# A change to a kernel

A Trainium2 kernel in Tile. Each change is traced through the code before it is run; then its result is given, and at the end why.

## The inputs

From the reference program:

~~~python
D_MODEL = 1024
BATCH = 1
SEQ = 512
DEPTH = 1
D_CONV = 1024
CONV_K = 31
D_RNN = 1280
LRU_HEADS = 16
LRU_BLOCK = D_RNN // LRU_HEADS
LRU_CONV_K = 4
LRU_C = 8.0
D_FF = ((int(math.ceil(8 * D_MODEL / 3)) + 255) // 256) * 256
IN_SPLITS = (2 * D_CONV, D_RNN, D_RNN, D_MODEL, D_MODEL)
D_IN = sum(IN_SPLITS)
EPS = 1e-6
kernel_name = "hybrid_conformer_conv_rglru_gated_block"
_drawn_inputs = setup_inputs
def setup_inputs(seed: int = 0) -> dict:
    key = jax.random.key(seed)
    ks = jax.random.split(key, 32)
    f32 = jnp.float32
    L = DEPTH
    def nrm(k, shape, fan_in, scale=1.0):
        return jax.random.normal(k, shape, f32) * (scale * fan_in ** -0.5)
    def small(k, shape, s=0.02):
        return jax.random.normal(k, shape, f32) * s
    x = jax.random.normal(ks[0], (BATCH, SEQ, D_MODEL), f32)
    a0 = jax.random.uniform(ks[16], (L, D_RNN), f32, 0.9, 0.999)
    lru_lambda = jnp.log(a0) - jnp.log1p(-a0)
    return {
        "x": x,
        "norm1_g": 1.0 + small(ks[1], (L, D_MODEL)),
        "w_in": nrm(ks[2], (L, D_MODEL, D_IN), D_MODEL),
        "b_in": small(ks[3], (L, D_IN)),
        "conv_dw_w": nrm(ks[4], (L, CONV_K, D_CONV), CONV_K),
        "conv_dw_b": small(ks[5], (L, D_CONV)),
        "conv_ln_g": 1.0 + small(ks[6], (L, D_CONV)),
        "conv_ln_b": small(ks[7], (L, D_CONV)),
        "conv_w_out": nrm(ks[8], (L, D_CONV, D_MODEL), D_CONV),
        "conv_b_out": small(ks[9], (L, D_MODEL)),
        "lru_conv_w": nrm(ks[10], (L, LRU_CONV_K, D_RNN), LRU_CONV_K),
        "lru_conv_b": small(ks[11], (L, D_RNN)),
        "lru_wa": nrm(ks[12], (L, LRU_HEADS, LRU_BLOCK, LRU_BLOCK), LRU_BLOCK),
        "lru_ba": small(ks[13], (L, D_RNN)),
        "lru_wx": nrm(ks[14], (L, LRU_HEADS, LRU_BLOCK, LRU_BLOCK), LRU_BLOCK),
        "lru_bx": small(ks[15], (L, D_RNN)),
        "lru_lambda": lru_lambda,
        "lru_w_out": nrm(ks[17], (L, D_RNN, D_MODEL), D_RNN),
        "w_mix_out": nrm(ks[18], (L, D_MODEL, D_MODEL), D_MODEL),
        "norm2_g": 1.0 + small(ks[19], (L, D_MODEL)),
        "ffn_w1": nrm(ks[20], (L, D_MODEL, D_FF), D_MODEL),
        "ffn_w3": nrm(ks[21], (L, D_MODEL, D_FF), D_MODEL),
        "ffn_w2": nrm(ks[22], (L, D_FF, D_MODEL), D_FF),
        "norm_f_g": 1.0 + small(ks[23], (D_MODEL,)),
    }
def setup_inputs(seed=0):
    import zlib
    import numpy as np
    out = dict(_drawn_inputs(seed))
    spreads = {}
    factors = {'norm1_g': 5.179,
     'b_in': 2.971,
     'conv_dw_b': 16.362,
     'conv_ln_g': 40.078,
     'conv_ln_b': 42.212,
     'conv_b_out': 30.379,
     'lru_conv_b': 11.073,
     'lru_ba': 41.321,
     'lru_bx': 35.742,
     'norm2_g': 16.303,
     'norm_f_g': 24.489}
    for name, (base, spread) in spreads.items():
        noise = np.random.default_rng([zlib.crc32(name.encode()), seed]).standard_normal(out[name].shape)
        drawn = base * np.exp(spread * noise) if base else spread * noise
        out[name] = __import__('jax').numpy.asarray(drawn.astype(out[name].dtype))
    for name, factor in factors.items():
        out[name] = (out[name] * factor).astype(out[name].dtype)
    return out
~~~

## The kernel

This version passes the check below.

~~~python
from contextlib import ExitStack
import concourse.bass as bass
import concourse.tile as tile
from concourse import mybir
from concourse.masks import make_identity
from concourse._compat import with_exitstack
F32 = mybir.dt.float32
F32R = mybir.dt.float32r
AF = mybir.ActivationFunctionType
ALU = mybir.AluOpType
P = 128
T = 512
D = 1024
DC = 1024
DR = 1280
DF = 2816
KC = 31
KL = 4
EPS = 1e-6
LRU_C = 8.0
NH, HB = 16, 80
NT = T // P
ND = D // P
NR = DR // P
NF = DF // P
SLOTS, SHORT, GATES = 59, 5, 6
RAW = 6
HL = 5
AHEAD = 4
WARM = 12
FEW, MANY = 32, 112
LAG = 12
PLAIN, FIRST = 0, (1, 2)
EARLY_SUMS, SUMS_AHEAD = 4, 3
SUMS_AT, SUMS_STEP, SUMS_LAG = 4, 3, 2
ROWS = [
    ("norm1_g", 8), ("b_in", 52), ("conv_dw_b", 8), ("conv_ln_g", 8), ("conv_ln_b", 8),
    ("conv_b_out", 8), ("lru_conv_b", 10), ("lru_ba", 10), ("lru_bx", 10),
    ("lru_lambda", 10), ("norm2_g", 8), ("lru_conv_w", 40),
    ("conv_dw_w", 248),
]
def gate_pieces():
    out = []
    for j in range(5):
        lo, hi = P * j, P * (j + 1)
        heads = range(lo // HB, (hi - 1) // HB + 1)
        main, runs, blocks, at = [], [], [], 0
        for h in heads:
            c0, c1 = max(lo, HB * h), min(hi, HB * (h + 1))
            main.append((c0 - lo, c1 - c0, c0 - lo, c1 - c0, h, c0 - HB * h, c0 - HB * h))
            for r0, r1 in ((HB * h, c0), (c1, HB * (h + 1))):
                if r1 > r0:
                    assert r0 // P == (r1 - 1) // P
                    runs.append((at, r1 - r0, r0 // P, r0 % P))
                    blocks.append((at, r1 - r0, c0 - lo, c1 - c0, h, r0 - HB * h, c0 - HB * h))
                    at += r1 - r0
        assert at == (112 if j % 2 else FEW)
        out.append((main, runs, blocks))
    return out
@with_exitstack
def tile_block(ctx, tc, a, out):
    nc = tc.nc
    pool = lambda name, bufs, **k: ctx.enter_context(tc.tile_pool(name=name, bufs=bufs, **k))
    consts = pool("consts", 1)
    raws = pool("raws", RAW)
    hls = pool("hls", HL)
    psum = pool("psum", 6, space=bass.MemoryType.PSUM)
    psum2 = pool("psum2", 2, space=bass.MemoryType.PSUM)
    def tiles(tag, bufs):
        p_ = pool(tag, bufs)
        return lambda name, dtype=F32: p_.tile([P, T], dtype, tag=tag, name=name)
    longt, shortt, gatet = tiles("long", SLOTS), tiles("short", SHORT), tiles("gate", GATES)
    def pairt(name, dtype=F32R):
        return longt(f"{name}h", dtype), longt(f"{name}l", dtype)
    def bank(name):
        return psum.tile([P, T], F32, tag="mm", name=name)
    def bank2(name):
        return psum2.tile([P, T], F32, tag="cv", name=name)
    vec, act, pe, pool_e = nc.vector, nc.scalar, nc.tensor, nc.gpsimd
    newest = {}
    def sub(eng, o, x, y):
        return eng.tensor_tensor(out=o, in0=x, in1=y, op=ALU.subtract)
    def split_to(h, l, full, eng, copy=act.copy):
        copy(h, full)
        last = sub(eng, l, full, h.bitcast(F32))
        if eng is pool_e:
            newest["sub"] = last.ins
        return h, l
    def split(name, full, eng, p_=None, copy=act.copy):
        p_ = p_ or pairt(name)
        return split_to(*p_, full, eng, copy)
    chunks = []
    held = {}
    emitted = [0]
    def wchunk(key, src, kt, cols, where="hl", lo=pool_e, after=None):
        chunks.append((key, src, kt, cols, where, lo, after))
    def emit_chunk():
        key, src, kt, cols, where, lo, after = chunks[emitted[0]]
        emitted[0] += 1
        n = kt * cols
        if where == "made":
            raw = src()
        else:
            raw = raws.tile([P, 1024], F32, tag="raw", name=f"raw_{key}")
        rv = raw[:, :n]
        if where == "made":
            pass
        elif callable(src):
            src(raw)
        else:
            newest["load"] = nc.sync.dma_start(rv.rearrange("p (k n) -> p k n", k=kt), src).ins
        if where != "long":
            hl = hls.tile([P, 2, 1024], F32R, tag="hl", name=f"hl_{key}")
            h, l = split_to(hl[:, 0, :n], hl[:, 1, :n], rv, lo)
            if after:
                after(rv, h)
            held[key] = (h.rearrange("p (k n) -> p k n", k=kt), l.rearrange("p (k n) -> p k n", k=kt))
        else:
            held[key] = [
                split_to(longt(f"{key}h{i}", F32R), longt(f"{key}l{i}", F32R), rv[:, i * T : (i + 1) * T], lo)
                for i in range(2)
            ]
    def emit_to(n):
        while emitted[0] < min(len(chunks), n):
            emit_chunk()
    def weights(key, ahead=AHEAD):
        i = next(i for i, c in enumerate(chunks) if c[0] == key)
        emit_to(i + 1 + ahead)
        return held.pop(key)
    w_in = a["w_in"][0].rearrange("(k p) n -> p k n", p=P)
    def w_in_chunk(m):
        wchunk(f"in{m}", w_in[:, :, m * P : (m + 1) * P], ND, P)
    GLU, RX, RG, GA, GB = 0, 16, 26, 36, 44
    pieces = gate_pieces()
    gate_view = lambda v: v.rearrange("p (g e n) -> p g e n", g=2, e=2)
    def gate_chunk(j):
        main, runs, blocks = pieces[j % 5]
        def load(raw):
            pool_e.memset(raw[:, :512], 0.0)
            v = gate_view(raw[:, :512])
            for gi, name in enumerate(("lru_wa", "lru_wx")):
                for ei, blk in ((0, main), (1, blocks)):
                    for r, nr, c, ncol, h, hr, hc in blk:
                        nc.sync.dma_start(v[r : r + nr, gi, ei, c : c + ncol], a[name][0, h + 8 * (j // 5), hr : hr + nr, hc : hc + ncol])
        def below(rv, h):
            if j % 5 % 2 == 0:
                x, y_ = (gate_view(v)[:, :, 1, :] for v in (rv, h))
                vec.tensor_copy(y_[FEW : 2 * FEW], x[:FEW])
                sub(pool_e, y_[2 * FEW : 3 * FEW], x[:FEW], y_[:FEW].bitcast(F32))
        wchunk(f"gate{j}", load, 1, 512, after=below)
    ORDER = """u0 u1 rx0 rx1 gb0 rx2 u2 g0 rx3 gb1 g1 u3 rx4 g2 gb2 r0 r1 u4 g3 rx5 rg0 g4 rx6 rg1 u5 r2 r3 g5 rx7
        gb3 rg2 rx8 g6 rg3 u6 r4 r5 g7 rx9 gb4 rg4 u7 g8 r6 r7 rg5 gb5 g9 rg6 gb6 r8 r9 rg7 gb7 ga0 rg8 ga1 rg9
        ga2 ga3 ga4 ga5 ga6 ga7""".split()
    ORDER = [(t.rstrip("0123456789"), int(t.lstrip("abcdefghijklmnopqrstuvwxyz"))) for t in ORDER]
    for kind, j in ORDER:
        if kind == "g":
            gate_chunk(j)
        elif kind == "u":
            w_in_chunk(GLU + j)
            w_in_chunk(GLU + 8 + j)
        elif kind != "r":
            w_in_chunk({"rx": RX, "rg": RG, "gb": GB, "ga": GA}[kind] + j)
    lru_out = a["lru_w_out"][0].rearrange("(k p) n -> p k n", p=P)
    for j in range(8):
        for hf in range(2):
            wchunk(f"lo{j}_{hf}", lru_out[:, 5 * hf : 5 * hf + 5, j * P : (j + 1) * P], 5, P, lo=vec)
    conv_out = a["conv_w_out"][0].rearrange("(k p) n -> p k n", p=P)
    for j in [0, 4, 1, 5, 2, 6, 3, 7]:
        wchunk(f"co{j}", conv_out[:, :, j * P : (j + 1) * P], ND, P, lo=vec)
    dram = ctx.enter_context(tc.tile_pool(name="dram", bufs=1, space=bass.MemoryType.DRAM))
    class Quartered:
        def __init__(self, name, w, kh, lo, parts=()):
            self.name, self.w, self.kh = name, w, kh
            self.parts = {n: [None] * kh for n in parts}
            kept = [n for n in ("t2", "t1", "t4", "t3") if n not in parts]
            self.sums = [dram.tile([P, len(kept) * T], F32, tag=f"{name}s_{k}", name=f"{name}s_{k}") for k in range(kh)]
            self.at = {}
            def quarter(n, k):
                if n[0] == "t":
                    return self.sums_at(n, k)
                i, h = int(n[1]) - 1, int(n[2]) - 1
                return w[:, k + kh * i, h * T : (h + 1) * T]
            def chunk(key, of):
                def load(raw_t):
                    for i, q in enumerate(of):
                        nc.sync.dma_start(raw_t[:, i * T : (i + 1) * T], quarter(*q))
                for i, q in enumerate(of):
                    self.at[q] = (f"{name}{key}", i)
                wchunk(f"{name}{key}", load, len(of), T, lo=lo)
            for p_ in (("b11", "t1", "b21"), ("t2", "t3", "b22"), ("t4",)):
                p_ = [n for n in p_ if n not in parts]
                for k in range(kh):
                    if len(p_) % 2 and k % 2 == 0:
                        chunk(f"{p_[-1]}_{k}", [(p_[-1], i) for i in (k, k + 1) if i < kh])
                    if len(p_) > 1:
                        chunk(f"{p_[0]}_{k}", [(n, k) for n in p_[:2]])
        def sums_at(self, n, k, c0=0, c1=T):
            at = T * [n_ for n_ in ("t2", "t1", "t4", "t3") if n_ not in self.parts].index(n)
            return self.sums[k][:, at + c0 : at + c1]
        def order(self):
            return [j for k in range(self.kh) for j in (k, k + self.kh)]
        def get(self, k, *names, ahead=AHEAD):
            out = []
            for n in names:
                if n in self.parts:
                    out.append(self.parts[n][k])
                    continue
                key, i = self.at[n, k]
                if key not in self.loaded:
                    self.loaded[key] = weights(key, ahead)
                h, l = self.loaded[key]
                out.append((h[:, i, :], l[:, i, :]))
            return out
        loaded = {}
        def make_sums(self, k):
            q = [raws.tile([P, 1024], F32, tag="raw", name=f"{self.name}ws{k}_{i}") for i in range(2)]
            for i, v in enumerate(q):
                nc.sync.dma_start(v, self.w[:, k + self.kh * i, :])
            (q11, q12), (q21, q22) = ((v[:, :T], v[:, T:]) for v in q)
            sub(vec, q22, q22, q12)
            sub(vec, q12, q12, q11)
            vec.tensor_tensor(out=q11, in0=q22, in1=q11, op=ALU.add)
            sub(vec, q21, q21, q11)
            for n, v in (("t1", q12), ("t2", q11), ("t3", q22), ("t4", q21)):
                if n in self.parts:
                    self.parts[n][k] = split(f"{self.name}{n}{k}", v, vec)
                else:
                    nc.sync.dma_start(self.sums_at(n, k), v)
    mixq = Quartered("mx", a["w_mix_out"][0].rearrange("(k p) n -> p k n", p=P), ND // 2, vec, ("t1", "t4"))
    w1 = a["ffn_w1"][0].rearrange("(k p) n -> p k n", p=P)
    w3 = a["ffn_w3"][0].rearrange("(k p) n -> p k n", p=P)
    KF = NF // 2
    def f_quarter(n, k, w_, c0, c1):
        c, j = 4 * (int(n[1]) - 1), k + KF * (int(n[2]) - 1)
        return w_[:, c + c0 : c + c1, j * P : (j + 1) * P]
    f_raw = {}
    def f_load(n, k):
        raw = raws.tile([P, 1024], F32, tag="raw", name=f"raw_f{n}_{k}")
        for i, w_ in enumerate((w1, w3)):
            nc.sync.dma_start(raw[:, i * T : (i + 1) * T].rearrange("p (k n) -> p k n", k=4), f_quarter(n, k, w_, 0, 4))
        f_raw[n, k] = raw
        return raw
    def f_sums(k):
        q11, q12, q21, q22 = (f_raw[n, k] for n in ("b11", "b12", "b21", "b22"))
        sub(pool_e, q22, q22, q12)
        sub(pool_e, q12, q12, q11)
        pool_e.tensor_tensor(out=q11, in0=q22, in1=q11, op=ALU.add)
        sub(pool_e, q21, q21, q11)
        for n, v in (("t1", q12), ("t2", q11), ("t3", q22), ("t4", q21)):
            f_raw[n, k] = v
    def f_chunk(n, k):
        def source():
            if n[0] == "t":
                return f_raw[n, k]
            if n == "b22":
                f_load("b12", k)
            return f_load(n, k)
        wchunk(f"f{n}_{k}", source, 8, P, "made", vec, (lambda rv, h: f_sums(k)) if n == "b22" else None)
    def plain_chunks(k):
        for j in (k, k + KF):
            wchunk(f"f1_{j}", w1[:, :, j * P : (j + 1) * P], ND, P, lo=vec)
            wchunk(f"f3_{j}", w3[:, :, j * P : (j + 1) * P], ND, P, lo=vec)
    for k in FIRST:
        f_chunk("b11", k)
        f_chunk("b21", k)
    plain_chunks(PLAIN)
    for k in range(KF):
        if k != PLAIN:
            for n in ("b22", "t2", "t1", "t3", "t4") if k in FIRST else ("b11", "b21", "b22", "t2", "t1", "t3", "t4"):
                f_chunk(n, k)
    outq = Quartered("o", a["ffn_w2"][0].rearrange("(k p) n -> p k n", p=P), NF // 2, vec)
    def make_out_sums():
        todo = [(k, c) for k in range(KF) for c in (0, 256)]
        sums_due = []
        n = 0
        while todo or sums_due:
            if sums_due and n >= sums_due[0][0]:
                sums_due.pop(0)[1]()
            if todo and n >= SUMS_AT and (n - SUMS_AT) % SUMS_STEP == 0:
                k, c = todo.pop(0)
                raw = raws.tile([P, 1024], F32, tag="raw", name=f"ows{k}_{c}")
                with tc.issue_after(newest["load"]):
                    for i in range(2):
                        nc.sync.dma_start(
                            raw[:, 512 * i : 512 * i + 512].rearrange("p (h n) -> p h n", h=2),
                            outq.w[:, k + KF * i, :].rearrange("p (h n) -> p h n", h=2)[:, :, c : c + 256],
                        )
                def sums(raw=raw, k=k, c=c):
                    q11, q12, q21, q22 = (raw[:, 256 * m : 256 * m + 256] for m in range(4))
                    with tc.issue_after(newest["sub"]):
                        sub(pool_e, q22, q22, q12)
                        sub(pool_e, q12, q12, q11)
                        pool_e.tensor_tensor(out=q11, in0=q22, in1=q11, op=ALU.add)
                        sub(pool_e, q21, q21, q11)
                        pool_e.dma_start(
                            outq.sums[k][:, :].rearrange("p (m n) -> p m n", m=4)[:, :, c : c + 256],
                            raw.rearrange("p (m n) -> p m n", m=4),
                        )
                sums_due.append((n + SUMS_LAG, sums))
            n += 1
            yield
    x2_kept = [[dram.tile([P, T], F32, tag=f"x2k{t}{h}", name=f"x2k{t}{h}") for h in range(2)] for t in range(NT)]
    n_rows = sum(n for _, n in ROWS)
    n_first = ROWS[0][1] + ROWS[1][1]
    par = consts.tile([P, n_rows], F32, name="par")
    row_at = lambda c: (0, c) if c < n_first else (1 + (c - n_first) // P, (c - n_first) % P)
    at, col, parts = 0, {}, []
    for name, n in ROWS:
        col[name] = at
        src = a[name]
        src = src.rearrange("l k (c p) -> (l k c) p", p=P) if len(src.shape) == 3 else src.rearrange("l (c p) -> (l c) p", p=P)
        done = 0
        while done < n:
            m = min(n - done, P - row_at(at + done)[1])
            parts.append((at + done, m, src[done : done + m, :]))
            done += m
        at += n
    rowt = [longt(f"rows{b}") for b in range(row_at(n_rows - 1)[0] + 1)]
    def load_rows(i):
        lo, m, src = parts[i]
        b, r = row_at(lo)
        nc.sync.dma_start(rowt[b][r : r + m, :P], src)
    x_nat = a["x"].rearrange("b (t p) d -> p (b t) d", p=P)
    xt = [[longt(f"x{t}{h}") for h in range(2)] for t in range(NT)]
    def load_x(t):
        for h in range(2):
            nc.sync.dma_start(xt[t][h], x_nat[:, t, h * T : (h + 1) * T])
    eps_t = consts.tile([P, 1], F32, name="eps_t")
    vec.memset(eps_t, EPS)
    warm = consts.tile([P, 1], F32, name="warm")
    act.activation(warm, eps_t, AF.Sqrt)
    ident = consts.tile([P, P], F32, name="ident")
    make_identity(nc, ident)
    ones = consts.tile([P, P], F32, name="ones")
    vec.memset(ones, 1.0)
    onesr = consts.tile([P, P], F32R, name="onesr")
    act.copy(onesr, ones)
    wp = bank2("warm")
    for _ in range(WARM):
        pe.matmul(wp[:, :P], ones, ones, start=True, stop=True)
    first = [i for i, (lo, _, _) in enumerate(parts) if lo < n_first]
    load_x(0)
    load_x(1)
    for i in first:
        load_rows(i)
    def rows_turned(c0, c1):
        pt = bank2(f"par_ps{c0}")
        for c in range(c0, c1, P):
            m = min(P, c1 - c)
            pe.transpose(pt[:, c - c0 : c - c0 + m], rowt[row_at(c)[0]][:m, :P], ident[:m, :m])
        vec.tensor_copy(par[:, c0:c1], pt[:, : c1 - c0])
    def pc(name, i):
        return par[:, col[name] + i : col[name] + i + 1]
    def mm3(ps, ws, xs, lo_last=False):
        n = 3 * len(ws)
        i = 0
        three = [((wh, xh), (wh, xl), (wl, xh)) for (wh, wl), (xh, xl) in zip(ws, xs)]
        if lo_last:
            three = [q[:2] for q in three] + [q[2:] for q in three]
        for l, r in (q for qs in three for q in qs):
            pe.matmul(ps, l, r, start=i == 0, stop=i == n - 1)
            i += 1
    def w_tiles(key, kt, ahead=AHEAD):
        h, l = weights(key, ahead)
        return [(h[:, k, :], l[:, k, :]) for k in range(kt)]
    stats = consts.tile([P, 3 * NT, 3], F32, name="stats")
    n_stats = [0]
    def rstd_begin(half, junk):
        i = n_stats[0]
        n_stats[0] += 1
        ss, r = stats[:, i, :2], stats[:, i, 2:3]
        act.activation(junk, half, AF.Square, accum_out=ss[:, 0:1])
        vec.tensor_scalar(out=ss[:, 0:1], in0=ss[:, 0:1], scalar1=1.0 / D, scalar2=EPS, op0=ALU.mult, op1=ALU.add)
        return ss, r
    def rstd_end(begun, half, junk):
        ss, r = begun
        act.activation(junk, half, AF.Square, accum_out=ss[:, 1:2])
        act.activation(r, ss[:, 1:2], AF.Sqrt, scale=1.0 / D, bias=ss[:, 0:1])
        vec.reciprocal(r, r)
        return r
    def rstd_of(halves, junk, between=None):
        begun = rstd_begin(halves[0], junk[0])
        if between:
            between()
        return rstd_end(begun, halves[1], junk[1])
    def turn_half(name, rows, gname, dest, hf, bk, some=range(ND)):
        cs = slice(hf * 256, hf * 256 + 256)
        for c in some:
            ps = bk[c % len(bk)](f"{name}{hf}{c}")
            for t in range(2):
                src = rows[2 * hf + t][c // 4][:, (c % 4) * P : (c % 4 + 1) * P]
                pe.transpose(ps[:, t * P : (t + 1) * P], src, ident)
            g = pc(gname, c)
            h, l = (v[:, cs] for v in dest[c])
            act.activation(h, ps[:, :256], AF.Copy, scale=g)
            last = vec.scalar_tensor_tensor(out=l, in0=ps[:, :256], scalar=g, in1=h.bitcast(F32), op0=ALU.mult, op1=ALU.subtract)
        return last.ins
    def parts_of(pair_tiles, cs=slice(0, T)):
        return [(h[:, cs], l[:, cs]) for h, l in pair_tiles]
    h1p = [pairt(f"h1{c}") for c in range(ND)]
    def norm1_rows(t):
        junk = [shortt(f"n1j{t}{h}") for h in range(2)]
        r = rstd_of(xt[t], junk)
        for h in range(2):
            vec.tensor_scalar(out=xt[t][h], in0=xt[t][h], scalar1=r, scalar2=None, op0=ALU.mult)
    HALVES = [slice(0, 256), slice(256, 512)]
    EARLY = 2
    EARLY_IN = [(GLU + j + 8 * o) for j in range(EARLY) for o in range(2)]
    early = []
    def early_mm(i, hf):
        m = EARLY_IN[i]
        if hf == 0:
            early.append((m, w_tiles(f"in{m}", ND, 0), bank(f"z{m}")))
        _, ws, ps = early[i]
        mm3(ps[:, HALVES[hf]], ws, parts_of(h1p, HALVES[hf]), lo_last=hf == 0)
    ET = mybir.EngineType
    with tc.manual_schedule(engines={ET.PE, ET.Activation, ET.DVE, ET.SP}):
        norm1_rows(0)
        norm1_rows(1)
        rows_turned(0, n_first)
        emit_to(1)
        turn_half("tx", xt, "norm1_g", h1p, 0, [bank, bank, bank, bank2])
        emit_to(2)
        load_x(2)
        load_x(3)
        norm1_rows(2)
        norm1_rows(3)
        emit_to(3)
        for i in range(len(parts)):
            if i not in first:
                load_rows(i)
        early_mm(0, 0)
        early_mm(1, 0)
        turn_half("tx", xt, "norm1_g", h1p, 1, [bank2, bank, bank])
        emit_to(4)
        early_mm(2, 0)
        early_mm(3, 0)
        rows_turned(n_first, n_rows)
        for i in range(4):
            early_mm(i, 1)
    h1 = parts_of(h1p)
    lam = par[:, col["lru_lambda"] : col["lru_lambda"] + NR]
    sm = consts.tile([P, 6, NR], F32, name="sm")
    ab, e, s, s2, po, c4 = (sm[:, i, :] for i in range(6))
    vec.tensor_scalar(out=e, in0=lam, scalar1=-1.0, scalar2=None, op0=ALU.mult)
    vec.tensor_tensor(out=ab, in0=lam, in1=e, op=ALU.max)
    vec.tensor_scalar(out=c4, in0=e, scalar1=0.0, scalar2=None, op0=ALU.max)
    act.activation(e, ab, AF.Exp, scale=-1.0)
    vec.tensor_scalar(out=s, in0=e, scalar1=2.0, scalar2=None, op0=ALU.add)
    vec.reciprocal(s, s)
    vec.tensor_tensor(out=s, in0=s, in1=e, op=ALU.mult)
    vec.tensor_tensor(out=s2, in0=s, in1=s, op=ALU.mult)
    n_terms = 9
    vec.tensor_scalar(out=po, in0=s2, scalar1=1.0 / (2 * n_terms - 1), scalar2=1.0 / (2 * n_terms - 3), op0=ALU.mult, op1=ALU.add)
    for k in range(n_terms - 3, -1, -1):
        vec.tensor_tensor(out=po, in0=po, in1=s2, op=ALU.mult)
        vec.tensor_scalar(out=po, in0=po, scalar1=1.0 / (2 * k + 1), scalar2=None, op0=ALU.add)
    vec.tensor_tensor(out=po, in0=po, in1=s, op=ALU.mult)
    vec.scalar_tensor_tensor(out=c4, in0=po, scalar=2.0, in1=c4, op0=ALU.mult, op1=ALU.add)
    c8 = consts.tile([P, NR], F32, name="c8")
    vec.tensor_scalar(out=c8, in0=c4, scalar1=-LRU_C / 2, scalar2=None, op0=ALU.mult)
    vec.tensor_scalar(out=c4, in0=c4, scalar1=-LRU_C / 4, scalar2=None, op0=ALU.mult)
    bh = consts.tile([P, 2, NR], F32, name="bh")
    for g, name in enumerate(("lru_ba", "lru_bx")):
        vec.tensor_scalar(out=bh[:, g, :], in0=par[:, col[name] : col[name] + NR], scalar1=0.5, scalar2=None, op0=ALU.mult)
    def b_in(m):
        return pc("b_in", m)
    ready = {m: ps for m, _, ps in early}
    def in_mm(m):
        if m in ready:
            return ready.pop(m)
        ws = w_tiles(f"in{m}", ND)
        ps = bank(f"z{m}")
        mm3(ps, ws, h1)
        return ps
    u = []
    un = []
    def dw(c, s):
        return pc("conv_dw_w", (KC - 1 - s) * 8 + c)
    def beside():
        tot = None
        for c0 in range(0, 8, 2):
            while len(u) < c0 + 2:
                yield
            cs = (c0, c0 + 1)
            acc = {}
            for c in cs:
                acc[c] = bank2(f"cv{c}")
                act.activation(acc[c], u[c], AF.Identity, scale=dw(c, 0), bias=pc("conv_dw_b", c))
            for s in range(1, KC):
                for c in cs:
                    vec.scalar_tensor_tensor(out=acc[c][:, s:], in0=u[c][:, : T - s], scalar=dw(c, s), in1=acc[c][:, s:], op0=ALU.mult, op1=ALU.add)
                    yield
            for c in cs:
                act.copy(u[c], acc[c])
                yield
        uc = u
        def column_mean(name, tot, scale):
            ps = bank2(f"{name}p")
            for i, v in enumerate(tot):
                pe.matmul(ps, onesr, v, start=i == 0, stop=i == 1)
            act.activation(ps, ps, AF.Copy, scale=scale)
            return ps
        def pause(n):
            for _ in range(n):
                yield
        tot = longt("lnmt")
        vec.tensor_tensor(out=tot, in0=uc[0], in1=uc[1], op=ALU.add)
        for c in range(2, 8):
            yield
            vec.tensor_tensor(out=tot, in0=tot, in1=uc[c], op=ALU.add)
        tot = split("lnms", tot, vec)
        yield from pause(LAG)
        mean = column_mean("lnm", tot, 1.0 / DC)
        yield
        tot = longt("lnvt")
        for c in range(8):
            sub(vec, uc[c], uc[c], mean)
            q = tot if c == 0 else shortt(f"sq{c}")
            act.activation(q, uc[c], AF.Square)
            yield
            if c:
                vec.tensor_tensor(out=tot, in0=tot, in1=q, op=ALU.add)
                yield
        tot = split("lnvs", tot, vec)
        yield from pause(LAG)
        rs = column_mean("lnv", tot, 1.0 / DC)
        act.activation(rs, rs, AF.Sqrt, bias=eps_t)
        vec.reciprocal(rs, rs)
        yield from pause(5)
        for c in range(8):
            vec.tensor_tensor(out=uc[c], in0=uc[c], in1=rs, op=ALU.mult)
            yield
            act.activation(uc[c], uc[c], AF.Silu, scale=pc("conv_ln_g", c), bias=pc("conv_ln_b", c))
            un.append(split(f"un{c}", uc[c], vec))
            yield
    side = beside()
    def run_beside(n):
        for _ in range(n):
            next(side, None)
    def glu(j):
        pv = in_mm(GLU + j)
        run_beside(6 if j > 1 else 0)
        pg = in_mm(GLU + 8 + j)
        sg = shortt(f"sg{j}")
        act.activation(sg, pg, AF.Sigmoid, bias=b_in(GLU + 8 + j))
        uj = longt(f"u{j}")
        vec.scalar_tensor_tensor(out=uj, in0=pv, scalar=b_in(GLU + j), in1=sg, op0=ALU.add, op1=ALU.mult)
        u.append(uj)
        run_beside(6 if j else 0)
    xb, xbp = [], []
    def rx(j):
        ps = in_mm(RX + j)
        act.activation(ps, ps, AF.Identity, bias=b_in(RX + j))
        o = longt(f"xb{j}")
        lw = lambda s: pc("lru_conv_w", (KL - 1 - s) * NR + j)
        act.activation(o, ps, AF.Identity, scale=lw(0), bias=pc("lru_conv_b", j))
        for s in range(1, KL):
            vec.scalar_tensor_tensor(out=o[:, s:], in0=ps[:, : T - s], scalar=lw(s), in1=o[:, s:], op0=ALU.mult, op1=ALU.add)
        xb.append(o)
        p_ = pairt(f"xb{j}")
        split(f"xb{j}", o, vec, p_)
        xbp.append(p_)
        ext_in(j)
    ext = {}
    def ext_in(i):
        g5, i5 = i - i % 5, i % 5
        for j5 in range(5):
            for at_, nr, tl, r0 in pieces[j5][1]:
                if tl != i5:
                    continue
                key = g5 + j5
                if key not in ext:
                    ext[key] = pairt(f"ext{key}") if j5 % 2 else (longt(f"ext{key}", F32R),)
                src = [v[r0 : r0 + nr, :].bitcast(F32) for v in xbp[i]]
                places = [(0, at_, 0), (1, at_, 1)] if j5 % 2 else [(0, at_ + FEW * k, k % 2) for k in range(3)]
                for d, at0, k in places:
                    nc.sync.dma_start(ext[key][d][at0 : at0 + nr, :].bitcast(F32), src[k])
    hs = xb
    def gates(j):
        hv, lv = (gate_view(v[:, 0, :]) for v in weights(f"gate{j}"))
        j5 = j % 5
        banks = []
        for g in range(2):
            ps = bank(f"g{j}_{g}")
            (wh, oh), (wl, ol) = ((v[:, g, 0, :], v[:, g, 1, :]) for v in (hv, lv))
            xh, xl = xbp[j]
            mms = [(wh, xh), (wh, xl), (wl, xh)]
            if j5 % 2:
                eh, el = ext[j]
                mms += [(l[:MANY], r[:MANY]) for l, r in ((oh, eh), (oh, el), (ol, eh))]
            else:
                mms.append((oh[: 3 * FEW], ext[j][0][: 3 * FEW]))
            for k, (l, r) in enumerate(mms):
                pe.matmul(ps, l, r, start=k == 0, stop=k == len(mms) - 1)
            banks.append(ps)
        r_, i_ = banks
        th = gatet(f"th{j}")
        act.activation(th, r_, AF.Tanh, scale=0.5, bias=bh[:, 0, j : j + 1])
        act.activation(i_, i_, AF.Tanh, scale=0.5, bias=bh[:, 1, j : j + 1])
        A = gatet(f"ea{j}")
        act.activation(A, th, AF.Exp, scale=c8[:, j : j + 1], bias=c8[:, j : j + 1])
        act.activation(r_, th, AF.Tanh, scale=c4[:, j : j + 1], bias=c4[:, j : j + 1])
        vec.scalar_tensor_tensor(out=r_, in0=A, scalar=1.0, in1=r_, op0=ALU.add, op1=ALU.mult)
        vec.scalar_tensor_tensor(out=xb[j], in0=i_, scalar=1.0, in1=xb[j], op0=ALU.add, op1=ALU.mult)
        vec.tensor_scalar(out=A, in0=r_, scalar1=1.0, scalar2=None, op0=ALU.add)
        vec.scalar_tensor_tensor(out=th, in0=A, scalar=1.0, in1=r_, op0=ALU.add, op1=ALU.mult)
        rec[j] = A, th
    rec = {}
    def recur(j):
        A, m2 = rec.pop(j)
        mu = bank(f"mu{j}")
        act.activation(mu, m2, AF.Sqrt, scale=-0.25)
        vec.tensor_tensor(out=mu, in0=xb[j], in1=mu, op=ALU.mult)
        vec.tensor_tensor_scan(xb[j], A, mu, 0.0, op0=ALU.mult, op1=ALU.add)
    sgb, sga = [None] * 8, [None] * 8
    def sig(base, j, dest, name):
        ps = in_mm(base + j)
        dest[j] = longt(f"{name}{j}")
        act.activation(dest[j], ps, AF.Sigmoid, bias=b_in(base + j))
    y = []
    def rg(j):
        ps = in_mm(RG + j)
        act.activation(ps, ps, AF.Gelu_apprx_tanh, bias=b_in(RG + j))
        vec.tensor_tensor(out=ps, in0=hs[j], in1=ps, op=ALU.mult)
        y.append(split(f"y{j}", ps, vec))
    sums_steps = make_out_sums()
    for kind, j in ORDER:
        next(sums_steps, None)
        if kind == "u":
            glu(j)
        elif kind == "rx":
            rx(j)
            run_beside(4)
        elif kind == "g":
            gates(j)
        elif kind == "r":
            recur(j)
        elif kind == "rg":
            rg(j)
            run_beside(6)
        elif kind == "gb":
            sig(GB, j, sgb, "sgb")
            run_beside(6)
        else:
            sig(GA, j, sga, "sga")
            run_beside(8)
    for j in range(8):
        ws = w_tiles(f"lo{j}_0", 5) + w_tiles(f"lo{j}_1", 5)
        ps = bank(f"yb{j}")
        mm3(ps, ws, y)
        vec.tensor_tensor(out=sgb[j], in0=ps, in1=sgb[j], op=ALU.mult)
        run_beside(8)
        next(sums_steps, None)
        if j in (2, 4, 6):
            mixq.make_sums(j // 2 - 1)
    yb = sgb
    run_beside(1000)
    for _ in sums_steps:
        pass
    add = lambda o, x, y: vec.tensor_tensor(out=o, in0=x, in1=y, op=ALU.add)
    LO, HI = HALVES
    class Sevenfold:
        def __init__(self, q):
            self.q, self.uv, self.ops = q, {}, {}
            self.name, self.kh = q.name, q.kh
        def tile(self, j, make):
            k, i = j % self.kh, j // self.kh
            if i == 0:
                self.uv[k] = longt(f"{self.name}u{k}"), longt(f"{self.name}v{k}")
            for dst, cs in zip(self.uv[k], HALVES):
                make(cs, dst[:, HALVES[i]])
            if i and self.name != "o":
                self.pair(k)
        def pair(self, k):
            n = self.name
            if k in self.ops:
                return
            ua, va = self.uv[k]
            u_ = split(f"{n}us{k}", ua, vec)
            s1 = shortt(f"{n}s1{k}")[:, LO]
            add(s1, va[:, LO], va[:, HI])
            sp = longt(f"{n}s1p{k}", F32R)
            split_to(sp[:, LO], sp[:, HI], s1, vec)
            e = (gatet if n == "o" and k < GATES else longt)(f"{n}e{k}")
            sub(vec, e[:, HI], ua[:, LO], va[:, LO])
            sub(vec, va[:, LO], s1, ua[:, LO])
            sub(vec, e[:, LO], ua[:, HI], va[:, LO])
            self.ops[k] = u_, sp, e, va
        def product(self, banks, i, x_, w_, start, stop, again=False):
            (xh, xl), (wh, wl) = x_, w_
            ts = slice(i * P, (i + 1) * P)
            for n, (l_, r_) in enumerate(((xh, wh), (xh, wl), (xl, wh))):
                pe.matmul(banks[i], l_[:, ts], r_, start=start and n == 0, stop=stop and n == 2, skip_group_check=again)
        def run(self, sums, begun, end):
            n, kh, get = self.name, self.kh, self.q.get
            quarter = lambda p_, cs: tuple(v[:, cs] for v in p_)
            plus = lambda t, h, b_: add(sums[t][h], b_, sums[t][h])
            late = []
            r1, r2, r5 = ([bank(f"{n}{r}{i}") for i in range(2)] for r in ("r1", "r2", "r5"))
            for k in range(kh):
                for kk in range(min(kh, k + 1 + SUMS_AHEAD)):
                    self.pair(kk)
                wb21, wb11, wt1 = get(k, "b21", "b11", "t1")
                u_, sp, e, va = self.ops[k]
                todo = [(r1, quarter(u_, LO), wb11), (r2, quarter(u_, HI), wb21), (r5, (sp[:, LO], sp[:, HI]), wt1)]
                ends = k == kh - 1
                order = [(r, i) for i in range(2) for r in (0, 1)] + [(2, 0), (2, 1)] if ends else [(r, i) for r in range(3) for i in range(2)]
                for r, i in order:
                    self.product(todo[r][0], i, *todo[r][1:], k == 0, ends)
                    if ends and r == 1:
                        plus(i, 0, r1[i])
                        plus(i, 0, r2[i])
                late.append((split(f"{n}eb{k}", e, vec), split(f"{n}vb{k}", va, vec)))
                if k == 0:
                    begun()
            r2, r7 = [bank(f"{n}r3{i}") for i in range(2)], [bank2(f"{n}r7{i}") for i in range(2)]
            def second(k, wb22, wt2, wt3):
                e, va = late[k]
                todo = [(r7, quarter(e, HI), wt3), (r1, quarter(va, LO), wt2), (r2, quarter(e, LO), wb22)]
                ends = k == kh - 1
                order = [(r, i) for i in range(2) for r in (1, 2)] + [(0, 0), (0, 1)] if ends else [(r, i) for r in range(3) for i in range(2)]
                for r, i in order:
                    self.product(todo[r][0], i, *todo[r][1:], r != 1 and k == 0, ends, r == 1)
            def third(i, ks):
                for k in ks:
                    self.product(r1, i, quarter(late[k][1], HI), *get(k, "t4"), False, k == kh - 1, True)
            for k in range(kh - 1):
                second(k, *get(k, "b22", "t2", "t3"))
                if k == 0:
                    for i in range(2):
                        plus(i, 1, r5[i])
                        plus(2 + i, 1, r5[i])
            act.activation(warm, late[-1][1][0][:, :1].bitcast(F32), AF.Sqrt, scale=0.0, bias=eps_t)
            last = get(kh - 1, "b22", "t2", "t3", ahead=AHEAD - 1)
            end(lambda: second(kh - 1, *last), plus, r1, r2, r7, third)
    m7 = Sevenfold(mixq)
    for n, j in enumerate(mixq.order()):
        ws = w_tiles(f"co{j}", ND)
        ps = bank(f"ya{j}")
        mm3(ps, ws, un)
        o = sga[j]
        vec.scalar_tensor_tensor(out=o, in0=ps, scalar=pc("conv_b_out", j), in1=o, op0=ALU.add, op1=ALU.mult)
        m7.tile(j, lambda cs, dst: add(dst, o[:, cs], yb[j][:, cs]))
        if n == 0:
            mixq.make_sums(3)
    x2 = [[longt(f"x2{t}{h}") for h in range(2)] for t in range(NT)]
    for t in range(NT):
        for h in range(2):
            nc.sync.dma_start(x2[t][h], x_nat[:, t, h * T : (h + 1) * T])
    h2p = [pairt(f"h2{c}") for c in range(ND)]
    xs = []
    def mix_end(second, plus, r1, r2, r7, third):
        sc = [[longt(f"xs{t}{h}") for h in range(2)] for t in range(NT)]
        xs.extend(sc)
        begun = [rstd_begin(x2[t][0], sc[t][0]) for t in range(2)]
        def scaled(t, h):
            r = rstd_end(begun[t], x2[t][h], sc[t][h])
            for i in range(2):
                vec.tensor_scalar(out=sc[t][i], in0=x2[t][i], scalar1=r, scalar2=None, op0=ALU.mult)
                nc.sync.dma_start(x2_kept[t][i][:, :], x2[t][i])
        with tc.manual_schedule(engines={ET.PE, ET.Activation, ET.DVE}):
            second()
            plus(0, 1, r1[0])
            plus(0, 1, r2[0])
            plus(2, 1, r1[0])
            plus(1, 1, r1[1])
            plus(1, 1, r2[1])
            plus(3, 1, r1[1])
            for t in range(2):
                scaled(t, 1)
            for i in range(2):
                third(i, range(2))
            for q in range(2):
                turn_half("th", xs, "norm2_g", h2p, 0, [bank], range(4 * q, 4 * q + 4))
                for i in range(2):
                    third(i, [2 + q])
            for i in range(2):
                plus(2 + i, 1, r7[i])
                plus(2 + i, 0, r7[i])
            begun.extend(rstd_begin(x2[t][1], sc[t][1]) for t in (2, 3))
            emit_to(emitted[0] + 1)
            for i in range(2):
                plus(2 + i, 0, r1[i])
            for t in (2, 3):
                scaled(t, 0)
    m7.run(x2, lambda: None, mix_end)
    o7 = Sevenfold(outq)
    def ffn_out(j, p1, p3):
        s_ = shortt(f"si{j}")
        act.activation(s_, p1, AF.Silu)
        o7.tile(j, lambda cs, dst: vec.tensor_tensor(out=dst, in0=s_[:, cs], in1=p3[:, cs], op=ALU.mult))
    def f_product(ps, k, x_, w_, again=False, ahead=AHEAD):
        h, l = weights(f"f{w_}_{k}", ahead)
        for i in range(2):
            for c, (xh, xl) in enumerate(x_):
                for m, (lw, rx_) in enumerate(((h, xh), (h, xl), (l, xh))):
                    pe.matmul(
                        ps[:, HALVES[i]], lw[:, 4 * i + c, :], rx_, start=not (again or i or c or m),
                        stop=bool(i and c == 3 and m == 2), skip_group_check=True,
                    )
    first = {}
    for k in FIRST:
        first[k] = bank(f"fr1_{k}"), bank(f"fr2_{k}")
        for i, (ps, w_) in enumerate(zip(first[k], ("b11", "b21"))):
            f_product(ps, k, parts_of(h2p[4 * i : 4 * i + 4], HALVES[0]), w_, ahead=0)
    turned = turn_half("th", xs, "norm2_g", h2p, 1, [bank2])
    h2 = parts_of(h2p)
    with tc.issue_after(turned):
        emit_to(emitted[0] + 3)
    f_in = {n: [] for n in ("a11", "a12", "a22", "s1", "s2", "s3", "s4")}
    def f_inputs():
        for k in range(4):
            a1, a2 = [longt(f"hf{c}") for c in (k, k + 4)]
            for v, c in ((a1, k), (a2, k + 4)):
                pool_e.tensor_tensor(out=v, in0=h2p[c][0].bitcast(F32), in1=h2p[c][1].bitcast(F32), op=ALU.add)
            g = [longt(f"hs{k}_{i}") for i in range(2)]
            s1, s2, s3, s4 = (v[:, cs] for v in g for cs in HALVES)
            add(s1, a1[:, HI], a2[:, HI])
            sub(vec, s2, s1, a1[:, LO])
            sub(vec, s3, a1[:, LO], a1[:, HI])
            sub(vec, s4, a2[:, LO], s2)
            s12, s34 = [split(f"hs{k}_{i}", v, vec) for i, v in enumerate(g)]
            for n, p_, cs in (
                ("a11", h2p[k], LO), ("a12", h2p[k + 4], LO), ("a22", h2p[k + 4], HI),
                ("s1", s12, LO), ("s2", s12, HI), ("s3", s34, LO), ("s4", s34, HI),
            ):
                f_in[n].append(tuple(v[:, cs] for v in p_))
    with tc.issue_after(turned):
        f_inputs()
    def begun(k, r1, r2):
        c11 = shortt(f"c11_{k}")
        act.copy(c11, r1)
        add(c11, r2, c11)
        u_, v_ = o7.uv[k] = longt(f"ou{k}"), longt(f"ov{k}")
        f_out(c11, u_[:, LO])
    def f_out(c, dst):
        act.activation(c[:, LO], c[:, LO], AF.Silu)
        vec.tensor_tensor(out=dst, in0=c[:, LO], in1=c[:, HI], op=ALU.mult)
    for k in FIRST:
        begun(k, *first[k])
    for j in (PLAIN, PLAIN + KF):
        p1, p3 = bank(f"f1_{j}"), bank(f"f3_{j}")
        mm3(p1, w_tiles(f"f1_{j}", ND), h2)
        mm3(p3, w_tiles(f"f3_{j}", ND), h2)
        ffn_out(j, p1, p3)
    def ffn_seven(k):
        def product(ps, x_, w_, again=False):
            f_product(ps, k, f_in[x_], w_, again)
        if k in FIRST:
            r1 = first[k][0]
        else:
            r1, r2 = bank(f"fr1_{k}"), bank2(f"fr2_{k}")
            product(r1, "a11", "b11")
            product(r2, "a12", "b21")
            begun(k, r1, r2)
        u_, v_ = o7.uv[k]
        r3, r5, r7 = bank(f"fr3_{k}"), bank2(f"fr5_{k}"), bank(f"fr7_{k}")
        product(r3, "s4", "b22")
        product(r1, "s2", "t2", True)
        q = shortt(f"q_{k}")
        act.copy(q, r1)
        product(r5, "s1", "t1")
        add(q, r5, q)
        c12 = shortt(f"c12_{k}")
        add(c12, r3, q)
        f_out(c12, u_[:, HI])
        product(r7, "s3", "t3")
        c21 = shortt(f"c21_{k}")
        act.copy(c21, r7)
        add(q, r7, q)
        f_out(q, v_[:, HI])
        product(r1, "a22", "t4", True)
        add(c21, r1, c21)
        f_out(c21, v_[:, LO])
    for k in range(KF):
        if k != PLAIN:
            ffn_seven(k)
        if k < EARLY_SUMS:
            o7.pair(k)
    x2 = [[longt(f"x2b{t}{h}") for h in range(2)] for t in range(NT)]
    gf = pairt("gf", F32)
    o_nat = out.rearrange("b (t p) d -> p (b t) d", p=P)
    def loads():
        for t in range(NT):
            for h in range(2):
                nc.sync.dma_start(x2[t][h], x2_kept[t][h][:, :])
        for h in range(2):
            nc.sync.dma_start(gf[h], a["norm_f_g"][h * T : (h + 1) * T].partition_broadcast(P))
    def finish(t, rest=None):
        h = 1 if rest else 0
        o = [shortt(f"of{t}{i}") for i in range(2)]
        def scaled(i):
            vec.tensor_tensor(out=o[i], in0=x2[t][i], in1=gf[i], op=ALU.mult)
        def between():
            scaled(h)
            if rest:
                rest()
            scaled(1 - h)
        r = rstd_of([x2[t][h], x2[t][1 - h]], [bank(f"jk{t}{i}") for i in range(2)], between)
        vec.tensor_scalar(out=o[1 - h], in0=o[1 - h], scalar1=r, scalar2=None, op0=ALU.mult)
        if t == 2:
            vec.tensor_scalar(out=o[h], in0=o[h], scalar1=r, scalar2=None, op0=ALU.mult)
        else:
            act.activation(o[h], o[h], AF.Copy, scale=r)
        for i in (1 - h, h):
            nc.sync.dma_start(o_nat[:, t, i * T : (i + 1) * T], o[i])
    def out_end(second, plus, r1, r2, r7, third):
        kh, hold = outq.kh, 3
        second()
        for i in range(2):
            plus(i, 1, r1[i])
            plus(i, 1, r2[i])
            plus(2 + i, 1, r1[i])
        for i in range(2):
            finish(i)
        for i in range(2):
            for h in (1, 0):
                plus(2 + i, h, r7[i])
        for k in range(kh - hold):
            for i in range(2):
                third(i, [k])
        for k in range(kh - hold, kh):
            outq.get(k, "t4")
        for i in range(2):
            def rest():
                third(i, range(kh - hold, kh))
                plus(2 + i, 0, r1[i])
            finish(2 + i, rest)
    o7.run(x2, loads, out_end)
_INS = [
    "x", "norm1_g", "w_in", "b_in", "conv_dw_w", "conv_dw_b", "conv_ln_g", "conv_ln_b",
    "conv_w_out", "conv_b_out", "lru_conv_w", "lru_conv_b", "lru_wa", "lru_ba", "lru_wx",
    "lru_bx", "lru_lambda", "lru_w_out", "w_mix_out", "norm2_g", "ffn_w1", "ffn_w3", "ffn_w2",
    "norm_f_g",
]
_OUTS = [((1, T, D), "float32")]
def kernel(**inputs):
    import numpy as _np
    import concourse.bacc as _bacc
    import concourse.tile as _tile
    from concourse import mybir as _mybir
    from concourse.bass_utils import run_bass_kernel_spmd as _run
    nc = _bacc.Bacc("TRN2", target_bir_lowering=False, num_devices=1)
    arrays, args = {}, {}
    for name in _INS:
        arr = _np.ascontiguousarray(inputs[name])
        arrays[f"in_{name}_dram"] = arr
        args[name] = nc.dram_tensor(f"in_{name}_dram", arr.shape, _mybir.dt.from_np(arr.dtype), kind="ExternalInput").ap()
    outs = [
        nc.dram_tensor(f"out_{i}_dram", shape, _mybir.dt.from_np(_np.dtype(dtype)), kind="ExternalOutput").ap()
        for i, (shape, dtype) in enumerate(_OUTS)
    ]
    with _tile.TileContext(nc) as tc:
        tile_block(tc, args, outs[0])
    r = _run(nc, [arrays], core_ids=[0])
    return r.results[0]["out_0_dram"]
~~~

## The check

Each version is built for the chip and then run in the instruction-level simulator with its race detector on. The run must end, and the outputs must be finite and agree with the reference within bounds. A version can fail by a data race, a semaphore race, a deadlock, NaN or inf, wrong values, a read of memory that it has not written, or a refusal by the build. The simulator fills memory that was never written with NaN and refuses most reads of bytes that still belong to an earlier tile. Tile gives a tile its slot at its first write; tiles of one tag take their slots in the order in which the code first writes them, while other ready work may be reordered; a deadlock over slots is found when the kernel is built. The race detector takes semaphore waits and drains, with what follows from them, as order. Queue order serves between TensorE's matmuls and transposes, except in the row-tile case below; on another engine it does not order a compute instruction's write after an earlier compute instruction's read, whatever the distance. It also counts as data races, when nothing orders them, two engines on one PSUM bank and 32-partition quadrant, reads included; two matmuls from different row tiles of one tiling mode into one bank and quadrant; and two Pool instructions in which different Q7 cores both read or both write the same 16 partitions, the cores being counted from each operand's start partition. A wait on an engine's compute instruction covers its earlier compute instructions. Most reads of SBUF or PSUM bytes last written under another tensor's name are refused, padding included.

## Change 1, to the kernel above

~~~diff
--- before.py
+++ after.py
@@ -24,7 +24,7 @@
 NR = DR // P
 NF = DF // P
 SLOTS, SHORT, GATES = 59, 5, 6
-RAW = 6
+RAW = 4
 HL = 5
 AHEAD = 4
 WARM = 12
@@ -64,6 +64,7 @@
     consts = pool("consts", 1)
     raws = pool("raws", RAW)
     hls = pool("hls", HL)
+    wsums = pool("wsums", 2)
     psum = pool("psum", 6, space=bass.MemoryType.PSUM)
     psum2 = pool("psum2", 2, space=bass.MemoryType.PSUM)
     def tiles(tag, bufs):
@@ -132,16 +133,22 @@
         wchunk(f"in{m}", w_in[:, :, m * P : (m + 1) * P], ND, P)
     GLU, RX, RG, GA, GB = 0, 16, 26, 36, 44
     pieces = gate_pieces()
+    dram = ctx.enter_context(tc.tile_pool(name="dram", bufs=1, space=bass.MemoryType.DRAM))
+    both = dram.tile([DR, 2 * HB], F32, tag="both", name="both")
+    gate_rows = both.rearrange("r (g n) -> r g n", g=2)
+    def load_gates():
+        for gi, name in enumerate(("lru_wa", "lru_wx")):
+            nc.sync.dma_start(gate_rows[:, gi, :], a[name][0].rearrange("h r n -> (h r) n"))
     gate_view = lambda v: v.rearrange("p (g e n) -> p g e n", g=2, e=2)
     def gate_chunk(j):
         main, runs, blocks = pieces[j % 5]
         def load(raw):
             pool_e.memset(raw[:, :512], 0.0)
             v = gate_view(raw[:, :512])
-            for gi, name in enumerate(("lru_wa", "lru_wx")):
-                for ei, blk in ((0, main), (1, blocks)):
-                    for r, nr, c, ncol, h, hr, hc in blk:
-                        nc.sync.dma_start(v[r : r + nr, gi, ei, c : c + ncol], a[name][0, h + 8 * (j // 5), hr : hr + nr, hc : hc + ncol])
+            for ei, blk in ((0, main), (1, blocks)):
+                for r, nr, c, ncol, h, hr, hc in blk:
+                    at_ = HB * (h + 8 * (j // 5)) + hr
+                    nc.sync.dma_start(v[r : r + nr, :, ei, c : c + ncol], gate_rows[at_ : at_ + nr, :, hc : hc + ncol])
         def below(rv, h):
             if j % 5 % 2 == 0:
                 x, y_ = (gate_view(v)[:, :, 1, :] for v in (rv, h))
@@ -167,7 +174,6 @@
     conv_out = a["conv_w_out"][0].rearrange("(k p) n -> p k n", p=P)
     for j in [0, 4, 1, 5, 2, 6, 3, 7]:
         wchunk(f"co{j}", conv_out[:, :, j * P : (j + 1) * P], ND, P, lo=vec)
-    dram = ctx.enter_context(tc.tile_pool(name="dram", bufs=1, space=bass.MemoryType.DRAM))
     class Quartered:
         def __init__(self, name, w, kh, lo, parts=()):
             self.name, self.w, self.kh = name, w, kh
@@ -235,7 +241,8 @@
         return w_[:, c + c0 : c + c1, j * P : (j + 1) * P]
     f_raw = {}
     def f_load(n, k):
-        raw = raws.tile([P, 1024], F32, tag="raw", name=f"raw_f{n}_{k}")
+        p_, tag = (wsums, "wsum") if n == "b12" else (raws, "raw")
+        raw = p_.tile([P, 1024], F32, tag=tag, name=f"raw_f{n}_{k}")
         for i, w_ in enumerate((w1, w3)):
             nc.sync.dma_start(raw[:, i * T : (i + 1) * T].rearrange("p (k n) -> p k n", k=4), f_quarter(n, k, w_, 0, 4))
         f_raw[n, k] = raw
@@ -278,7 +285,7 @@
                 sums_due.pop(0)[1]()
             if todo and n >= SUMS_AT and (n - SUMS_AT) % SUMS_STEP == 0:
                 k, c = todo.pop(0)
-                raw = raws.tile([P, 1024], F32, tag="raw", name=f"ows{k}_{c}")
+                raw = wsums.tile([P, 1024], F32, tag="wsum", name=f"ows{k}_{c}")
                 with tc.issue_after(newest["load"]):
                     for i in range(2):
                         nc.sync.dma_start(
@@ -429,6 +436,7 @@
         for i in range(len(parts)):
             if i not in first:
                 load_rows(i)
+        load_gates()
         early_mm(0, 0)
         early_mm(1, 0)
         turn_half("tx", xt, "norm1_g", h1p, 1, [bank2, bank, bank])
~~~

### Trace

1. Hunks in order.
- `RAW = 6` becomes `RAW = 4`: pool `raws`, tag "raw", [P, 1024] fp32, 4 KiB per partition each.
- New pool `wsums` with 2 slots.
- DRAM pool `dram` moves up. New DRAM tile `both` is [1280, 160], with view `gate_rows` [1280, 2, 80] and writer `load_gates`.
- `gate_chunk.load` now reads `gate_rows` with one DMA for both gates.
- The old `dram` line is removed.
- `f_load` puts only "b12" under tag "wsum".
- `make_out_sums` tiles `ows*` move to tag "wsum".
- `load_gates()` is called in the manual schedule after the late `load_rows`.

2. Space. Before, `raws` took 6 x 4 KiB. Now it is 4 x 4 KiB plus 2 x 4 KiB for `wsums`. The SBUF total does not change, and DRAM grows by 1280 x 160 x 4 bytes = 800 KiB.

3. Does `load_gates` write what the gate chunks read? `a[name][0]` is [16, 80, 80], and "h r n -> (h r) n" gives [1280, 80]. It is written into `gate_rows[:, gi, :]`, also [1280, 80]. The reader uses `at_ = HB * (h + 8 * (j // 5)) + hr`. For j=0 and the first main block, h=0, hr=0, nr=80, so rows 0:80, columns 0:80. For j=9, pieces[4] spans 512..640 with heads 6 and 7. Head 7 has c0=560, hr=0, so at_ = 80*15 = 1200 and rows run 1200:1280, exactly the end. The block for head 6 has c0=512 and hr=32, so at_ = 80*14+32 = 1152, 48 rows, ending at 1200. Both indices agree with the old `a[name][0, h + 8*(j//5), hr:hr+nr, ...]`.

4. Are the shapes legal for the DMA? The destination `v[r:r+nr, :, ei, c:c+ncol]` is [nr, 2, ncol] with partition in dim 0 and a later step of 256 elements inside the row. The source is [nr, 2, ncol]. The partition comes from dim 0 alone, as the Trainium skill's DMA page requires, and the last dim is contiguous.

5. Is `both` written before its first read in code order? In `ORDER`, chunks before g0 are u0 (2), u1 (2), rx0, rx1, gb0, rx2, u2 (2), so `gate0` is chunk index 10. At the call of `load_gates()` only `emit_to(3)` has run. The gate reads are traced later, both sides are accesses of the tile `both`, and Tile gives the read a wait on the writing DMAs' semaphores. Queue order is not needed. This closes on the traced dependence.

6. `wsums` in `make_out_sums`. Tiles are made at n=4, 7, 10, ..., and sums come at n+2, in order. The tile from n=4 is last read by its store, traced at n=6, before the tile of n=7. One tile is live at a time in code order and 2 slots suffice. All 22 tiles precede any `b12`, since `for _ in sums_steps` drains the generator before the mix product.

7. `wsums` in `f_load`. `b12` is loaded when chunk `b22` is emitted, and its last reader is chunk `t1`. The next `b12` comes with the next k's `b22`, after that `t1`. One is live at a time, so this is fine as well.

8. Does tag "raw" still fit in 4 slots? Ordinary chunks hold one raw until their `act.copy` and `sub`. `make_sums` holds two, and its readers are all traced in that same call, so it needs two slots only. The "made" chunks differ: `f_raw[n, k] = raw` keeps the tile for later readers.

9. Chunk order for the feed-forward part. `for k in FIRST` with FIRST = (1, 2) appends `b11_1, b21_1, b11_2, b21_2`. Then comes `plain_chunks(PLAIN)` with PLAIN = 0 and KF = 11: `f1_0, f3_0, f1_11, f3_11`. Only then does the k loop append, for k=1, `b22, t2, t1, t3, t4`. `emit_chunk` walks this list strictly by `emitted[0]`, whatever the value of `ahead`.

10. Walking the slots, with earlier raws all released (their splits are traced and depend on no later raw):
- `b11_1`: `f_load` takes raw slot 1.
- `b21_1`: slot 2.
- `b11_2`: slot 3.
- `b21_2`: slot 4.
- `f1_0`: `raws.tile(...)`, whose first write is its load DMA, needs a fifth.

11. Could any of the four be released by then? `f_sums(1)` reads `f_raw["b11", 1]` and `f_raw["b21", 1]` as q11 and q21 and writes them in place, and chunks `t2_1` and `t4_1` read them afterwards. `f_sums(2)` does the same for the k=2 pair. A release depends on all accessors. So `b11_1` is held until the split of `t2_1`, `b21_1` until that of `t4_1`, and the others longer still.

12. Can `f_sums(1)` run without the fifth slot? It is the `after` of chunk `b22_1` and needs q22, itself a tile of tag "raw". Its first write follows those of `f1_0`, `f3_0`, `f1_11` and `f3_11` in tag order. Even if it could go first, it would itself be a fifth tile. Hence `f1_0` waits for the release of one of four tiles, each release waits for `f_sums`, and `f_sums` waits for `b22_1`, which waits behind `f1_0`. Moving `b12` to the other pool removes one holder, at the `b22` step, and nothing at the plain chunks.

13. Check against the old count. With 6 slots, four were held and two rotated for the plain chunks. At `b22_1`, `b12_1` and `b22_1` made exactly six. With `b12` moved away the peak is five. The new constant 4 is one short.

14. Remaining places. For k=3 onward, `b11, b21, b22` make three raws, and the t chunks take none, so those trips would fit. The gate chunk uses one raw as before, and its `below` still reads `x` from that raw right after the split.

15. Weighing. The gate staging through DRAM indexes correctly and is ordered by the tile dependence. The slot cycle on tag "raw" does not depend on the schedule: five tiles must be live with four slots. It is met while the kernel is built, before any simulation could show a race or a value. The forecast is a deadlock over slots, at the first write of `raw_f1_0`.

Verdict before the run: it deadlocks (chance of passing: 3 in 100).

### Result

The version deadlocked.

~~~text
DeadlockException: Deadlock detected!
Tile raw_fb12_3_5015 (needed by I-5016, InstDMACopy from kernel.py::247) is waiting for a slot of tag 'wsum' of pool 'wsums' (bufs=2); all of that tag's slots are held by raw_fb12_1_4599, raw_fb12_2_4772.
Tile raw_f1_0_4491 (needed by I-4492, InstDMACopy from kernel.py::112) is waiting for a slot of tag 'raw' of pool 'raws' (bufs=4); all of that tag's slots are held by raw_fb11_1_4149, raw_fb11_2_4179, raw_fb21_1_4173, raw_fb21_2_4328.
If the tiles on a line above must be live at the same time, raise bufs= for their tag or give some of them another tag.
  line 962, in kernel: with _tile.TileContext(nc) as tc:
~~~

## Trying a fix

Steps 10 to 13 found it: raw_f1_0_4491 (I-4492) needs a fifth slot of tag 'raw' (bufs=4), held by the b11 and b21 raws of k=1 and 2. The 'wsum' line (bufs=2) follows: raw_fb12_1_4599 and raw_fb12_2_4772 block raw_fb12_3_5015. The repair moves one wsums slot to raws.

~~~diff
--- before.py
+++ after.py
@@ -25,5 +25,5 @@
 NF = DF // P
 SLOTS, SHORT, GATES = 59, 5, 6
-RAW = 4
+RAW = 5
 HL = 5
 AHEAD = 4
@@ -65,5 +65,5 @@
     raws = pool("raws", RAW)
     hls = pool("hls", HL)
-    wsums = pool("wsums", 2)
+    wsums = pool("wsums", 1)
     psum = pool("psum", 6, space=bass.MemoryType.PSUM)
     psum2 = pool("psum2", 2, space=bass.MemoryType.PSUM)
~~~

With five raw slots the plain chunks rotate through the fifth, which b22_1 then takes. One wsum slot serves because each ows tile is stored before the next is traced, and each b12 ends at its t1. The total stays 24 KiB; five plus two slots would add 4 KiB to an SBUF already near 208 KiB. The remaining risk is a fault in the DRAM staging of the gates that the deadlock hid, which looks small. Chance of passing: 88 in 100.

The patched version passed the check.

The run confirms that one more "raw" slot ends the deadlock and that a single "wsum" slot serves; the patched version was not run on a chip. The patch cures the fault. It gives up the second "wsum" slot, so the load of one `ows` tile can no longer overlap the sums and store of the one before, nor can the `b12` quarters overlap. The gate staging passed with the rest, but no run tested it alone.

## Why change 1 failed

The rule that decides the case is the check's: tiles of one tag are first written in the order in which the code writes them, so tiles held for a later use must leave enough slots for the tiles of their tag that are first written before that use, where that use waits for those first writes or for anything behind them; those tiles may share a slot in turn where each is released without that use. Before the change, `RAW = 6` left two slots to rotate through the plain chunks, and `b12_1` and `b22_1` then filled them.

On a chip. The build stops while the instructions are being ordered, so no program exists and nothing reaches a chip.

The trace in hindsight. The forecast was right, and steps 10 to 12 decided it: four tiles held, a fifth needed, and the release lying behind it. Step 7's "One is live at a time" holds in code order only: the message shows two `b12` tiles in "wsum" slots with a third waiting, because a load in its own pool can run ahead of the sums. Nothing in the verdict rests on it, and the patched version passes with a single slot there. Step 13's peak of five is borne out, since five "raw" slots are enough. The DRAM staging of the gates in steps 3 to 5 was left open by the build failure; the patched version keeps it and passes.

To carry over. When a change lowers the slots of a tag, count the tiles that are still held for a later use, here an in-place sum and the splits after it, when other tiles of that tag are first written. Check that each such first write in code order has a slot that is free, or is released without waiting for anything behind that write.
